# A change to a kernel

A Trainium2 kernel in raw Bass. Each change is traced through the code before it is run; then its result is given, and at the end why.

## The inputs

From the reference program:

~~~python
D_MODEL = 1024
BATCH = 1
SEQ = 256
DEPTH = 2
GRID_W = 64
CTX_LEN = 256
CONV_W = 256
CONV_K = 31
RET_HEADS = 6
RET_DK = 32
RET_DV = 64
RET_W = RET_HEADS * RET_DV
RET_CHUNK = 128
RET_GN_EPS = 1e-5
MLA_HEADS = 6
MLA_Q_RANK = 192
MLA_KV_RANK = 128
MLA_D_NOPE = 64
MLA_D_ROPE = 32
MLA_D_V = 64
MLA_W = MLA_HEADS * MLA_D_V
MLA_SCALE = (MLA_D_NOPE + MLA_D_ROPE) ** -0.5
Q_BLOCK = 128
MIX_W = CONV_W + RET_W + MLA_W
ROPE_DIM = 32
ROPE_PAIRS = ROPE_DIM // 4
ROPE_BASE = 10000.0
N_EXPERTS = 16
N_GROUPS = 4
EXPERTS_PER_GROUP = N_EXPERTS // N_GROUPS
TOP_K = 2
D_EXPERT = 256
EPS = 1e-6
IN_SIZES = (2 * CONV_W, RET_HEADS * RET_DK, RET_HEADS * RET_DK, RET_W, RET_W, RET_W,
            MLA_Q_RANK, MLA_KV_RANK, MLA_D_ROPE)
IN_COLS = 2 * CONV_W + 2 * RET_HEADS * RET_DK + 3 * RET_W + MLA_Q_RANK + MLA_KV_RANK + MLA_D_ROPE
kernel_name = "hymba_conv_retnet_mla_groupmoe_dit"
_drawn_inputs = setup_inputs
def setup_inputs(seed: int = 0) -> dict:
    key = jax.random.key(seed)
    ks = jax.random.split(key, 24)
    f32 = jnp.float32
    def nrm(k, shape, scale):
        return jax.random.normal(k, shape, f32) * scale
    D = D_MODEL
    return {
        "x": nrm(ks[0], (BATCH, SEQ, D), 1.0),
        "c": nrm(ks[1], (BATCH, D), 1.0),
        "ctx": nrm(ks[2], (BATCH, CTX_LEN, D), 1.0),
        "c_ctx": nrm(ks[3], (D,), 1.0),
        "ada_w": nrm(ks[4], (DEPTH, D, 6 * D), 0.5 * D ** -0.5),
        "ada_b": nrm(ks[5], (DEPTH, 6 * D), 0.02),
        "norm1_w": 1.0 + nrm(ks[6], (DEPTH, D), 0.05),
        "norm2_w": 1.0 + nrm(ks[7], (DEPTH, D), 0.05),
        "w_in": nrm(ks[8], (DEPTH, D, IN_COLS), D ** -0.5),
        "conv_dw": nrm(ks[9], (DEPTH, CONV_K, CONV_W), CONV_K ** -0.5),
        "conv_b": nrm(ks[10], (DEPTH, CONV_W), 0.02),
        "conv_ln_w": 1.0 + nrm(ks[11], (DEPTH, CONV_W), 0.05),
        "conv_ln_b": nrm(ks[12], (DEPTH, CONV_W), 0.02),
        "mla_q_norm_w": 1.0 + nrm(ks[13], (DEPTH, MLA_Q_RANK), 0.05),
        "mla_w_uq": nrm(ks[14], (DEPTH, MLA_Q_RANK, MLA_HEADS * (MLA_D_NOPE + MLA_D_ROPE)), MLA_Q_RANK ** -0.5),
        "mla_kv_norm_w": 1.0 + nrm(ks[15], (DEPTH, MLA_KV_RANK), 0.05),
        "mla_w_ukv": nrm(ks[16], (DEPTH, MLA_KV_RANK, MLA_HEADS * (MLA_D_NOPE + MLA_D_V)), MLA_KV_RANK ** -0.5),
        "w_out": nrm(ks[17], (DEPTH, MIX_W, D), MIX_W ** -0.5),
        "router_w": nrm(ks[18], (D, N_EXPERTS), D ** -0.5),
        "router_bias": nrm(ks[19], (N_EXPERTS,), 0.01),
        "moe_w_gate": nrm(ks[20], (DEPTH, N_EXPERTS, D, D_EXPERT), D ** -0.5),
        "moe_w_up": nrm(ks[21], (DEPTH, N_EXPERTS, D, D_EXPERT), D ** -0.5),
        "moe_w_down": nrm(ks[22], (DEPTH, N_EXPERTS, D_EXPERT, D), D_EXPERT ** -0.5),
        "final_norm_w": 1.0 + nrm(ks[23], (D,), 0.05),
    }
def setup_inputs(seed=0):
    import zlib
    import numpy as np
    out = dict(_drawn_inputs(seed))
    spreads = {}
    factors = {'conv_b': 8.0,
     'conv_ln_w': 2.747,
     'conv_ln_b': 5.76,
     'mla_q_norm_w': 8.0,
     'mla_kv_norm_w': 8.0}
    for name, (base, spread) in spreads.items():
        noise = np.random.default_rng([zlib.crc32(name.encode()), seed]).standard_normal(out[name].shape)
        drawn = base * np.exp(spread * noise) if base else spread * noise
        out[name] = __import__('jax').numpy.asarray(drawn.astype(out[name].dtype))
    for name, factor in factors.items():
        out[name] = (out[name] * factor).astype(out[name].dtype)
    return out
~~~

## The kernel

This version passes the check below. Parts that the changes do not touch are left out, as marked.

~~~python
from contextlib import ExitStack
import concourse.bass as bass
from concourse import mybir
P = 128
D = 1024
DEPTH = 2
SEQ = 256
NT = 4
KD = D // P
CONV_W, CONV_K = 256, 31
HEADS, RET_DK, RET_DV = 6, 32, 64
CHUNK_PAD = SEQ + CONV_K - 1
Q_RANK, KV_RANK, D_NOPE, D_ROPE, D_V = 192, 128, 64, 32, 64
D_QK = D_NOPE + D_ROPE
MLA_SCALE = float(D_QK) ** -0.5
N_EXPERTS, EPG, D_EXPERT = 16, 4, 256
N_GROUPS = N_EXPERTS // EPG
EPS, GN_EPS = 1e-6, 1e-5
QKW, VW = 2 * HEADS * RET_DK, HEADS * RET_DV
LATW = Q_RANK + KV_RANK + D_ROPE
BIG = 1e30
GROUP_SLOTS = 2 * P
SLOTS = (N_GROUPS + 1) * GROUP_SLOTS
SLOT_W = D + N_EXPERTS
F32 = mybir.dt.float32
BF16 = mybir.dt.bfloat16
ACT = mybir.ActivationFunctionType
ALU = mybir.AluOpType
AX_X = mybir.AxisListType.X
NQ = [4, 2]
QK_U, CONV_U, V_U, LAT_U, GF_U, GB_U = range(6)
UNIT_COLS = [(512, QKW), (0, 512), (896, VW), (2048, LATW), (1280, VW), (1664, VW)]
N_WSLOT = 3
SCALE_Q, SHIFT_Q, GATE_Q = 0, 1, 2
MOD_UNITS = [(SHIFT_Q, 0), (SHIFT_Q, 1), (SCALE_Q, 0), (SCALE_Q, 1), (GATE_Q, 0), (GATE_Q, 1)]
def gamma(h):
    return 1.0 - 2.0 ** (-5.0 - h)
def plan():
    units, mods, ends = [], [], []
    in_slot = [[] for _ in range(N_WSLOT)]
    for l in range(DEPTH):
        turning = []
        if l == 0:
            turning += [("ada", 0, 0, u) for u in range(4)]
# ... lines 45 to 51 stand in the diff
            units.append(unit)
        for slot, unit in [(c, ("out", l, c)) for c in range(2)] + \
                          [(2, ("ada", l + 1, 0, u)) for u in range(6) if l + 1 < DEPTH]:
            in_slot[slot].append(len(units))
            units.append(unit)
        ends.append(len(units))
        for a in range(2):
            for u, (q, half) in enumerate(MOD_UNITS):
                both = l == 0 or (a == 0 and q != GATE_Q)
                mods += [(l, a, u, s) for s in range(2 if both else 1)]
    return units, in_slot, ends, mods
def build(nc, dram, out):
    units, in_slot, layer_ends, mods = plan()
    unit_at = {u: n for n, u in enumerate(units)}
    mod_at = {m: n for n, m in enumerate(mods)}
    slot_at = {n: (j, ns.index(n)) for j, ns in enumerate(in_slot) for n in ns}
    ada_per_layer = 12
    def ada_at(l, a, u):
        return l * ada_per_layer + a * 6 + ((u + 2) % 6 if a else u)
    ada_by_experts = [min(ada_per_layer * (l + 1) + 6, ada_per_layer * DEPTH) for l in range(DEPTH)]
    group_passes = [N_GROUPS + (NQ[l] * P > 2 * GROUP_SLOTS - 1) for l in range(DEPTH)]
    def before(l, per):
        return sum(per[:l])
    with ExitStack() as ctx:
        def sb(name, shape, dt=F32):
            return ctx.enter_context(nc.sbuf_tensor(name, shape, dt))
        def sem(name):
            return ctx.enter_context(nc.semaphore(name))
        ps = ctx.enter_context(nc.psum_tensor("ps", [P, 8, 512], F32))
        wring = sb("wring", [P, N_WSLOT, 4096])
        x = sb("x", [P, NT, D])
        hT_buf = sb("hT_buf", [P, 4096])
        mod = sb("mod", [P, 3, 2, D])
        work1 = sb("work1", [P, 4096])
        decay = sb("decay", [P, 2, HEADS, SEQ])
        q_decay = sb("q_decay", [P, 2, 2, SEQ])
        k_decay = sb("k_decay", [P, 2, 2, HEADS])
        work2 = sb("work2", [P, 2176])
        convT = sb("convT", [P, 2, 512])
        tokens = sb("tokens", [P, 3 * NT * VW])
        v_mla = sb("v_mla", [P, NT, HEADS * D_V])
        o_mla = sb("o_mla", [P, NT, HEADS * D_V])
        stage = sb("stage", [P, 1536])
        tmp = sb("tmp", [P, 768])
        w_uq = sb("w_uq", [P, 2, HEADS * D_QK])
        w_ukv = sb("w_ukv", [P, HEADS * P])
        cqT = sb("cqT", [P, 2, 512])
        ckvT = sb("ckvT", [P, 512])
        sel = sb("sel", [P, 2, P])
        ident = sb("ident", [P, P])
        ones_mean = sb("ones_mean", [P, P])
        rope = sb("rope", [P, 2, 2, D_ROPE])
        router_w = sb("router_w", [P, KD, N_EXPERTS])
        c_raw = sb("c_raw", [P, 2, KD])
        c_pad = sb("c_pad", [P, KD, 32])
        conv_vec = sb("conv_vec", [P, 2, CONV_K + 3])
        dw = conv_vec[:, :, 0:CONV_K]
        q_norm = sb("q_norm", [P, 2])
        kv_norm = sb("kv_norm", [P, 1])
        eps_col = sb("eps_col", [P, 1])
        half_neg = sb("half_neg", [P, 12])
        rstd = sb("rstd", [P, NT])
        lat_sumsq = sb("lat_sumsq", [P, NT, 2])
        lat_rstd = sb("lat_rstd", [P, NT, 2])
        gn_mean = sb("gn_mean", [P, 2, 12])
        gn_rstd = sb("gn_rstd", [P, 2, 12])
        neg_max = sb("neg_max", [P, 2])
        prob_sum = sb("prob_sum", [P, NT, HEADS])
        aff = sb("aff", [P, NT, N_EXPERTS])
        r_bias = sb("r_bias", [P, N_EXPERTS])
        rank16 = sb("rank16", [P, N_EXPERTS])
        tri = sb("tri", [P, P])
        group_slot = sb("group_slot", [P, 2, N_GROUPS])
        slot_of = sb("slot_of", [P, NT], mybir.dt.uint32)
        ada_bias = sb("ada_bias", [P, 2, 512])
        gate_rows = sb("gate_rows", [P, 2, 512])
        flags = sb("flags", [1, 8], mybir.dt.int32)
# ... lines 129 to 197 left out
        s_ada_rows = sem("s_ada_rows")
        s_ada_bc = sem("s_ada_bc")
        s_mod = sem("s_mod")
# ... lines 201 to 305 left out
        PROJ_JOBS = [[(u, t) for u in (QK_U, V_U, LAT_U, GF_U, GB_U) for t in range(NT if u < GF_U else NQ[l])]
                     for l in range(DEPTH)]
        per_proj = [len(j) for j in PROJ_JOBS]
        def job_cols(l, u, t):
            unneeded = {QK_U: HEADS * RET_DK, LAT_U: Q_RANK}
# ... lines 311 to 330 left out
        def freed(n):
            kind, l = units[n][:2]
            if kind == "ada":
# ... lines 334 to 341 left out
        def _(sp):
            def load_unit(n):
# ... lines 344 to 352 left out
                if u[0] == "ada":
# ... lines 354 to 358 left out
                    if b >= 2:
                        sp.wait_ge(s_ada_rows, b - 1)
# ... lines 361 to 370 left out
            def load_norm_w(l, a):
                if a:
                    sp.wait_ge(s_score_ps, before(l + 1, per_attn))
                if l or a:
                    sp.wait_ge(s_mod, mod_at[(l if a else l - 1, 1 - a, 4, 0)])
# ... lines 376 to 442 left out
            for l in range(DEPTH):
# ... lines 444 to 449 left out
                for n in range(layer_ends[l - 1] if l else 0, layer_ends[l]):
# ... lines 451 to 458 left out
                    if units[n] == ("ada", l + 1, 0, 0) or (l == DEPTH - 1 and units[n] == ("out", l, 1)):
                        load_norm_w(l, 1)
                    if units[n] == ("ada", l + 1, 0, 1):
# ... lines 462 to 475 left out
                    if units[n] == ("in", 0, GB_U):
# ... lines 477 to 481 left out
                    if units[n] == ("ada", 0, 1, 1):
# ... lines 483 to 485 left out
            sp.wait_ge(s_mod, len(mods))
# ... lines 487 to 499 left out
        def _(pe):
            T = nc.tensor
            def modulate(l, a, u):
                n = ada_at(l, a, u)
                w_wait(pe, unit_at[("ada", l, a, u)])
                w = unit_view(unit_at[("ada", l, a, u)])
                if n >= 2:
                    pe.wait_ge(s_ada_rows, n - 1)
                for step in range(2):
                    for strip in range(4):
                        k = 2 * strip + step
                        last = T.matmul(ps[32 * strip:32 * strip + 32, (6 if a and u < 4 else 0) + n % 2, :], c_pad[:, k, :], w[:, k, :],
                                        start=(step == 0), stop=(step == 1),
                                        tile_position=(0, 32 * strip))
                last.then_inc(s_ada_part, 1)
            def broadcast(l, a, u):
                pe.wait_ge(s_ada_rows, ada_at(l, a, u) + 1)
                for s in range(2):
                    if (l, a, u, s) in mod_at:
                        b = mod_at[(l, a, u, s)]
                        if b >= 2:
                            pe.wait_ge(s_mod, b - 1)
# ... lines 522 to 534 left out
            def project_conv(l):
# ... lines 536 to 539 left out
                pe.wait_ge(s_ada_rows, l * ada_per_layer + (6 if l else 4))
                pe.wait_ge(s_mod, mod_at[(l, 0, 4, 0)])
# ... lines 542 to 547 left out
            def project(l, us, tiles=range(NT)):
                for i, (u, t) in enumerate(PROJ_JOBS[l]):
                    if u not in us or t not in tiles:
                        continue
                    j = before(l, per_proj) + i
                    cols = job_cols(l, u, t)
                    if u == QK_U:
                        pe.wait_ge(s_hT, 2 * (norm_base(l, 0) + t + 1))
                    n = unit_at[("in", l, u)]
                    if t == 0:
                        w_wait(pe, n)
                    w = unit_view(n)
                    if i >= 2:
                        pe.wait_ge(s_proj, j - 1)
                    for k in range(KD):
                        last = T.matmul(ps[:, 4 + j % 2, cols], hT[:, k, tok(t)], w[:, k, cols],
                                        start=(k == 0), stop=(k == KD - 1))
                    last.then_inc(s_proj_ps, 1)
            def transpose_qk(l):
                for t in range(NT):
                    if t < 2:
                        pe.wait_ge(s_qk_rope, 2 * l + t + 1)
                    else:
                        pe.wait_ge(s_proj, before(l, per_proj) + t + 1)
                        pe.wait_ge(s_qkT, 2 * (NT * l + t - 1))
                    for f, (c0, w) in enumerate(((0, 128), (128, 64), (192, 128), (320, 64))):
                        if f < 2 and t >= NQ[l]:
                            continue
                        last = T.transpose(ps[0:w, 6 + t % 2, f * P:(f + 1) * P], qk_tok[:, t, c0:c0 + w], ident[:, :])
                    last.then_inc(s_qkT_ps, 1)
            def transpose_latents(l):
                pe.wait_ge(s_qkT, 2 * NT * (l + 1))
                for t in range(NT):
                    pe.wait_ge(s_lat_norm, NT * l + t + 1)
                    if t >= 2:
                        pe.wait_ge(s_latT, lat_evacs(l, t - 1))
                    for f, (c0, w) in enumerate(((0, 96), (96, 96), (192, 128), (320, 32))):
                        if f < 2 and t >= NQ[l]:
                            continue
                        last = T.transpose(ps[0:w, 6 + t % 2, f * P:(f + 1) * P], lat_tok[:, t, c0:c0 + w], ident[:, :])
                    last.then_inc(s_latT_ps, 1)
            def retention(l, s):
                r0 = before(l, per_ret) + s * HEADS
                ahead = 4 if s == 0 else 2
                def scores(h0):
                    pair = (h0, h0 + 1)
                    for h in pair:
                        r = r0 + h
                        if s == 0 and h < 4:
                            pe.wait_ge(s_glu, 2 * (l + 1))
                            pe.wait_ge(s_sig, 2 * (l + 1))
                        elif s == 1 and h < 2:
                            pe.wait_ge((s_ccent, s_cstd)[h], (2 * (l + 1), l + 1)[h])
                        else:
                            pe.wait_ge(s_mask[0], r + 1 - ahead)
                            pe.wait_ge(s_mask[1], r + 1 - ahead)
                    for slot in range(2):
                        for h in pair:
                            q0, side = 32 * (h % 4), h // 4
                            last = T.matmul(ps[:, h % ahead, slot * SEQ:(slot + 1) * SEQ],
                                            qkT[q0:q0 + 32, 2 + side, tok(2 * s + slot)],
                                            qkT[q0:q0 + 32, side, s * SEQ:(s + 1) * SEQ], start=True, stop=True,
                                            tile_position=(q0, 0))
                            if slot == 1:
                                last.then_inc(s_ret_ps, 1)
                def sums(h):
                    r = r0 + h
                    at = h % 2 * SEQ
                    for f in range(2):
                        pe.wait_ge(s_mask[f], r + 1)
                    if s == 0:
                        side = h // 4
                        rows = (P, 64)[side]
                        for f in range(2):
                            T.matmul(ps[RET_DV * f:RET_DV * (f + 1), 4 + h // 2, at:at + SEQ],
                                     state[0:rows, h, f, :], q_state[0:rows, side, f, :],
                                     start=True, stop=False, tile_position=(0, RET_DV * f))
                    for n in range(2):
                        for f in range(2):
                            j = 1 - n if f else n
                            cols = tok(1 - f) if n else slice(0, SEQ)
                            last = T.matmul(ps[RET_DV * f:RET_DV * (f + 1), 4 + h // 2, at + cols.start:at + cols.stop],
                                            v_ret[:, 2 * s + j, h * RET_DV:(h + 1) * RET_DV], masked[r % 2][:, f, j, cols],
                                            start=(s == 1 and n == 0), stop=(n == 1), tile_position=(0, RET_DV * f))
                            if n == 1:
                                last.then_inc(s_ret_pv[f], 1)
                scores(0)
                if s == 0:
                    pe.wait_ge(s_state, HEADS * (l + 1))
                    pe.wait_ge(s_q_state, 2 * (l + 1))
                    scores(2)
                if s == 0:
                    pe.wait_ge(s_proj, before(l + 1, per_proj))
                    pe.wait_ge(s_latT, lat_evacs(l, NT))
                else:
                    pe.wait_ge(s_gn_y, 4 * (before(l, RET_PASSES) + s))
                for h in range(0, HEADS, 2):
                    if h + ahead < HEADS:
                        scores(h + ahead)
                    sums(h)
                    sums(h + 1)
            def context_state(l):
                pe.wait_ge(s_latT, lat_evacs(l, NT))
                pe.wait_ge(s_proj, before(l, per_proj) + 2 * NT)
                pe.wait_ge(s_k_state, 2 * (l + 1))
                for side, heads in enumerate((range(4), range(4, HEADS))):
                    for f in range(2):
                        for j in range(2):
                            for h in heads:
                                q0 = 32 * (h % 4)
                                last = T.matmul(ps[q0:q0 + 32, 7, (2 * side + f) * RET_DV:(2 * side + f + 1) * RET_DV],
                                                k_state[:, f, j, 32 * h:32 * h + 32], v_ret[:, 2 + j, h * RET_DV:(h + 1) * RET_DV],
                                                start=(j == 0), stop=(j == 1), tile_position=(0, q0))
                last.then_inc(s_state_ps, 1)
            def turn_retention(l, s):
                g = before(l, RET_PASSES) + s
                pe.wait_ge(s_retT, 3 * (g + 1))
                for i in range(2):
                    for h in range(HEADS):
                        bank, c0 = RET_BANKS[i][h // 4]
                        c0 += h % 4 * P
                        last = T.transpose(ps[:, bank, c0:c0 + P], retT[:, h, tok(i)], ident[:, :])
                    last.then_inc(s_retT_ps, 1)
            def conv_mean(l):
                for f in range(2):
                    pe.wait_ge(s_mask[f], before(l, per_ret) + HEADS)
                pe.wait_ge(s_taps, 2 * CONV_K * (l + 1))
                for c in range(2):
                    last = T.matmul(ps[:, 0, 0:NQ[l] * P], ones_mean[:, :], acc[:, c, 0:NQ[l] * P],
                                    start=(c == 0), stop=(c == 1))
                last.then_inc(s_cmean_ps, 1)
            def conv_var(l):
                pe.wait_ge(s_csq, 2 * (l + 1))
                for c in range(2):
                    last = T.matmul(ps[:, 1, 0:NQ[l] * P], ones_mean[:, :], conv_sq[:, c, 0:NQ[l] * P],
                                    start=(c == 0), stop=(c == 1))
                last.then_inc(s_cvar_ps, 1)
            def mla_job(l, i):
                job = MLA_JOBS[l][i]
                j = before(l, per_mla) + i
                bank = 2 + j % 2
                if i >= 2:
                    pe.wait_ge(s_mla_sb, j - 1)
                if job[0] == "k":
                    h = job[1]
                    last = T.matmul(ps[0:D_NOPE, bank, :], w_ukv[:, h * P:h * P + D_NOPE], ckvT[:, :],
                                    start=True, stop=True)
                elif job[0] == "v":
                    vs = w_ukv[:, :].rearrange("p (h n) -> p h n", h=HEADS)[:, :, D_NOPE:]
                    last = T.matmul(ps[:, bank, 0:HEADS * D_V], ckvT[:, tok(job[1])], vs, start=True, stop=True)
                else:
                    _, t, half = job
                    for k in range(2):
                        last = T.matmul(ps[:, bank, 0:288], cqT[0:96, k, tok(t)],
                                        w_uq[0:96, k, half * 288:(half + 1) * 288], start=(k == 0), stop=(k == 1))
                last.then_inc(s_mla_ps, 1)
            def transpose_q(l, t):
                i = before(l, NQ) + t
                if t < 2:
                    pe.wait_ge(s_q_rope, 2 * l + t + 1)
                else:
                    pe.wait_ge(s_mla_sb, before(l, per_mla) + 10 + 2 * (t + 1))
                if t == 0:
                    pe.wait_ge(s_cstd, l + 1)
                    for f in range(2):
# ... lines 713 to 719 left out
            def attention(l):
# ... lines 721 to 744 left out
                def values(i):
# ... lines 746 to 751 left out
                    if t >= 2 and h == 0:
                        pe.wait_ge(s_ada_rows, ada_per_layer * (l + 1) - (3 - t))
# ... lines 754 to 758 left out
                for i in range(len(items)):
# ... lines 760 to 764 left out
                    if i in MODULATE_AT[l]:
                        if i == MODULATE_AT[l][0]:
                            pe.wait_ge(s_gn_y, 4 * before(l + 1, RET_PASSES))
                        modulate(l, 1, MODULATE_AT[l].index(i))
                values(len(items) - 1)
            def project_out(l):
                i0 = before(l, NQ)
                pe.wait_ge(s_mod, mod_at[(l, 1, 4, 0)])
# ... lines 773 to 786 left out
                for t in range(NQ[l]):
                    pe.wait_ge(s_oT, 2 * (i0 + t + 1))
                    for c in range(2):
# ... lines 790 to 799 left out
                        if l + 1 < DEPTH and 1 <= i <= 6:
                            modulate(l + 1, 0, i - 1)
# ... lines 802 to 825 left out
            def experts(l):
# ... lines 827 to 915 left out
                        waiting["gu1"] += 1
                    for p in range(1, len(order)):
                        up(g, items, order[p])
                        if p < 4 and g < N_GROUPS - 1:
                            slot_round(g + 1, p)
                        turn(g, items, order[p - 1])
                        if p >= 2:
                            down(g, items, order[p - 2])
                    down(g, items, order[-2])
                    if waiting["dn"]:
                        pe.drain().then_inc(s_dn_used, waiting["dn"])
                        waiting["dn"] = 0
                    assert not waiting["gu0"] and not waiting["gu1"]
                def finish(g):
                    turn(g, WHOLE, 7)
                    down(g, WHOLE, 7)
                def settle():
                    pe.drain().then_inc(s_dn_used, waiting["dn"])
                    waiting["dn"] = 0
                pe.wait_ge(s_mod, mod_at[(l + 1, 0, 4, 0)] if l + 1 < DEPTH else len(mods))
                pe.wait_ge(s_flags, l + 1)
                for r in range(4):
                    slot_round(0, r)
                for g in range(N_GROUPS):
                    up(g, WHOLE, 0)
                    if g < N_GROUPS - 1:
                        slot_round(g + 1, 0)
                    if g:
                        finish(g - 1)
                    second = pe.value_load(flags[0:1, g:g + 1], min_val=0, max_val=1)
                    carried = dict(waiting)
                    with pe.If(second > 0):
                        body(g, WHOLE)
                    waiting.update(carried)
                    with pe.Else():
                        body(g, SHORT)
                finish(N_GROUPS - 1)
                settle()
                if group_passes[l] > N_GROUPS:
                    over = pe.value_load(flags[0:1, 4:5], min_val=0, max_val=1)
                    with pe.If(over > 0):
                        for r in range(4):
                            slot_round(N_GROUPS, r)
                        up(N_GROUPS, WHOLE, 0)
                        body(N_GROUPS, WHOLE)
                        finish(N_GROUPS)
                        settle()
                    with pe.Else():
                        for sem, n in ((s_up_ps, 8), (s_heT_ps, 8), (s_y_ps, 8), (s_slotT_ps, 4),
                                       (s_gu_used[0], EPG), (s_gu_used[1], EPG), (s_dn_used, EPG)):
                            pe.drain().then_inc(sem, n)
            pe.wait_ge(s_cond, 16 * N_COND)
            pe.wait_ge(s_cpad, 2)
            pe.wait_ge(s_ones, 1)
            for u in range(4):
                modulate(0, 0, u)
                if u:
                    broadcast(0, 0, u - 1)
            broadcast(0, 0, 3)
            pe.wait_ge(s_x, 16 * N_X)
            for l in range(DEPTH):
                if l:
                    for c in range(2):
                        pe.wait_ge(s_y[c], groups_before(l))
                transpose_h(l, 0, [0])
                for t in range(NT):
                    if t + 1 < NT:
                        transpose_h(l, 0, [t + 1])
                    project(l, (QK_U,), [t])
                project_conv(l)
                project(l, (V_U,))
                pe.wait_ge(s_glu, 2 * (l + 1))
                pe.wait_ge(s_sig, 2 * (l + 1))
                if l == 0:
                    modulate(l, 0, 4)
                    modulate(l, 0, 5)
                transpose_qk(l)
# ... lines 993 to 1001 stand in the diff
                retention(l, 0)
                conv_mean(l)
                turn_retention(l, 0)
                pe.wait_ge(s_small, 16 * N_SMALL * (l + 1))
                pe.wait_ge(s_uq, 16 * (l + 1))
                for i in range(10):
                    mla_job(l, i)
                conv_var(l)
                if RET_PASSES[l] == 2:
                    retention(l, 1)
                    turn_retention(l, 1)
                for i in range(4):
                    mla_job(l, 10 + i)
                for t in range(NQ[l]):
                    transpose_q(l, t)
                    if t + 2 < NQ[l]:
                        mla_job(l, 14 + 2 * t)
                        mla_job(l, 15 + 2 * t)
                attention(l)
                pe.wait_ge(s_pT, before(l + 1, per_attn))
                for u in range(4):
                    broadcast(l, 1, u)
                pe.wait_ge(s_mla_out, before(l + 1, NQ))
                project_out(l)
                route(l)
                for u in (4, 5):
                    broadcast(l, 1, u)
                if l + 1 < DEPTH:
                    for u in range(4):
                        broadcast(l + 1, 0, u)
                experts(l)
        @block.scalar
        def _(act):
            S = nc.scalar
            steps = [0]
            def chain(ins):
                steps[0] += 1
                ins.then_inc(s_act, 1)
                act.wait_ge(s_act, steps[0])
            for dst, src in (
                (c_raw[:, 0, :], dram["c"][0].rearrange("(p k) -> p k", k=KD)),
                (c_raw[:, 1, :], dram["c_ctx"].rearrange("(p k) -> p k", k=KD)),
                (sel[:, :, :], dram["const_sel"]),
            ):
                act.dma_start(dst, src).then_inc(s_cond, 16)
            def square_sums(l, a, tiles):
                for t in tiles:
                    i = norm_base(l, a) + t
                    if not (l or a):
                        act.wait_ge(*((s_ctx, 16) if t >= 2 else (s_x, 16 * N_X)))
                    if a:
                        act.wait_ge(s_x1, 2 * (before(l, NQ) + t + 1))
                    elif l:
                        act.wait_ge(s_x2, before(l - 1, NQ) + t + 1)
                    if i:
                        act.wait_ge(s_sumsq, i)
                    S.activation(square_junk, x[:, t, :], ACT.Square, accum_out=rstd[:, t:t + 1]).then_inc(s_sumsq, 1)
            def copy_hT(l, a, tiles):
                for t in tiles:
                    i = norm_base(l, a) + t
                    for b in range(2):
                        act.wait_ge(s_hT_ps, 2 * i + b + 1)
                        if a and t >= 2:
                            act.wait_ge(s_logit_ps, before(l, NQ) + t - 1)
                        dst = h2T[:, t % 2, 4 * b:4 * b + 4, :] if a else hT[:, 4 * b:4 * b + 4, tok(t)]
                        S.activation(dst, ps[:, 6 + b, :].rearrange("p (k n) -> p k n", k=4),
                                     ACT.Copy).then_inc(s_hT, 1)
            def project(l, us, tiles=range(NT)):
                dst = {QK_U: qk_tok, V_U: v_ret, LAT_U: lat_tok}
                for i, (u, t) in enumerate(PROJ_JOBS[l]):
                    if u not in us or t not in tiles:
                        continue
                    j = before(l, per_proj) + i
                    cols = job_cols(l, u, t)
                    act.wait_ge(s_proj_ps, j + 1)
                    if u == LAT_U and t == 0:
                        act.wait_ge(s_k_state, 2 * (l + 1))
                    got = ps[:, 4 + j % 2, cols]
                    if u in dst:
                        S.activation(dst[u][:, t, cols], got, ACT.Copy).then_inc(s_proj, 1)
                    else:
                        S.activation(gate_act[:, u - GF_U, t, :], got, ACT.Silu).then_inc(s_proj, 1)
                    if u == LAT_U:
                        act.wait_ge(s_proj, j + 1)
                        if NT * l + t:
                            act.wait_ge(s_lat_sq, NT * l + t)
                        if t < NQ[l]:
                            chain(S.activation(junk, lat_tok[:, t, 0:Q_RANK], ACT.Square,
                                               accum_out=lat_sumsq[:, t, 0:1]))
                        S.activation(junk[:, 0:KV_RANK], lat_tok[:, t, Q_RANK:Q_RANK + KV_RANK], ACT.Square,
                                     accum_out=lat_sumsq[:, t, 1:2]).then_inc(s_lat_sq, 1)
# ... lines 1093 to 1261 left out
            for l in range(DEPTH):
                square_sums(l, 0, range(NT))
                copy_hT(l, 0, [0])
                for t in range(NT):
                    if t + 1 < NT:
                        copy_hT(l, 0, [t + 1])
                    project(l, (QK_U,), [t])
# ... lines 1269 to 1271 left out
                project(l, (V_U,))
                copy_qkT(l)
                project(l, (LAT_U, GF_U, GB_U))
# ... lines 1275 to 1307 left out
        def _(dve):
# ... lines 1309 to 1314 left out
            def rows(l, a, u):
                n = ada_at(l, a, u)
                dve.wait_ge(s_ada_part, n + 1)
                dve.wait_ge(s_bias[n % 2], 16 * (n // 2 + 1))
                V.tensor_tensor(mod_rows(l, a, u), ps[:, (6 if a and u < 4 else 0) + n % 2, :], ada_bias[:, n % 2, :],
                                ALU.add).then_inc(s_ada_rows, 1)
            def bcast(l, a, u):
                q, half = MOD_UNITS[u]
                for s in range(2):
                    if (l, a, u, s) not in mod_at:
                        continue
                    b = mod_at[(l, a, u, s)]
                    dve.wait_ge(s_ada_bc, b + 1)
                    dst = mod[:, q, s, half * 512:(half + 1) * 512]
                    if q == SCALE_Q:
                        dve.wait_ge(s_normw, 16 * (2 * l + a + 1))
                        V.scalar_tensor_tensor(out=dst, in0=ps[:, 2 + b % 2, :], scalar=1.0,
                                               in1=norm_w[:, half * 512:(half + 1) * 512],
                                               op0=ALU.add, op1=ALU.mult).then_inc(s_mod, 1)
                    else:
                        V.tensor_copy(dst, ps[:, 2 + b % 2, :]).then_inc(s_mod, 1)
            def scale_tiles(l, a, tiles):
                dve.wait_ge(s_mod, mod_at[(l, a, 4, 0)])
# ... lines 1338 to 1469 left out
            def attention(l):
# ... lines 1471 to 1497 left out
                for i in range(len(items)):
# ... lines 1499 to 1506 left out
                    if i in MODULATE_AT[l]:
# ... lines 1508 to 1513 left out
                        rows(l, 1, u)
                finish(len(items) - 1)
            def residual(l):
                dve.wait_ge(s_oT_ps, 2 * before(l + 1, NQ))
                for t in range(NQ[l]):
                    for c in range(2):
# ... lines 1520 to 1527 left out
                        if l + 1 < DEPTH and 1 <= i <= 6:
                            rows(l + 1, 0, i - 1)
# ... lines 1530 to 1615 left out
                    gg = groups_before(l) + g
                    i = 8 * gg + k
                    if items is SHORT and k == 6:
                        dve.drain().then_inc(s_he, 4)
                    dve.wait_ge(s_silu, i + 1)
                    if ended(gg, items, k, 2) > 0:
                        dve.wait_ge(s_heT_ps, ended(gg, items, k, 2))
                    col = D + EPG * g + e
                    gate = over_gate[:, c, e:e + 1] if g == N_GROUPS else slot_tok[:, g % 2, c, col:col + 1]
                    V.scalar_tensor_tensor(out=he_buf[:, i % 2, :], in0=silu_buf[:, i % 2, :], scalar=gate,
                                           in1=ps[:, i % 2, D_EXPERT:2 * D_EXPERT], op0=ALU.mult, op1=ALU.mult).then_inc(s_he, 1)
                def rows_out(g, c):
                    gg = groups_before(l) + g
                    dve.wait_ge(s_y_ps, 8 * gg + 8 - c)
                    if gg:
                        dve.wait_ge(s_y_out[c], 16 * gg)
                    V.tensor_copy(y_moe[:, c, :], ps[:, 4 + 2 * c:6 + 2 * c, :].rearrange("p b n -> p (b n)")).then_inc(s_y[c], 1)
                def body(g, items):
                    for k in list(items)[1:]:
                        hidden(g, items, k)
                    if items is WHOLE:
                        rows_out(g, 1)
                    else:
                        dve.drain().then_inc(s_y[1], 1)
                dve.wait_ge(s_flags, l + 1)
                for g in range(N_GROUPS):
                    for c in range(2):
                        dve.wait_ge(s_slot[g % 2][c], 16 * (2 * l + g // 2 + 1))
                    hidden(g, WHOLE, 0)
                    if g:
                        rows_out(g - 1, 0)
                    second = dve.value_load(flags[0:1, g:g + 1], min_val=0, max_val=1)
                    with dve.If(second > 0):
                        body(g, WHOLE)
                    with dve.Else():
                        body(g, SHORT)
                rows_out(N_GROUPS - 1, 0)
                if group_passes[l] > N_GROUPS:
                    over = dve.value_load(flags[0:1, 4:5], min_val=0, max_val=1)
                    with dve.If(over > 0):
                        dve.wait_ge(s_over_slot, 32)
                        cols = slot_tok[:, 0, :, D:SLOT_W].rearrange("p c (g e) -> p c e g", g=N_GROUPS)
                        V.tensor_reduce(over_gate, cols, AX_X, ALU.add).then_inc(s_over_gate, 1)
                        dve.wait_ge(s_over_gate, 1)
                        hidden(N_GROUPS, WHOLE, 0)
                        body(N_GROUPS, WHOLE)
                        rows_out(N_GROUPS, 0)
                    with dve.Else():
                        dve.drain().then_inc(s_he, 8)
                        for c in range(2):
                            dve.drain().then_inc(s_y[c], 1)
            def combine(l):
                for t in range(NQ[l]):
                    dve.wait_ge(s_back[t], 16 * (l + 1))
                    chain(V.tensor_tensor(y_back[:, t, :], y_back[:, t, :], mod[:, GATE_Q, t // 2, :], ALU.mult))
                    V.tensor_tensor(x[:, t, :], x[:, t, :], y_back[:, t, :], ALU.add).then_inc(s_x2, 1)
                    if t and l + 1 < DEPTH:
                        scale_tiles(l + 1, 0, [t - 1])
                if l + 1 < DEPTH:
                    scale_tiles(l + 1, 0, [NT - 1])
            for u in range(4):
                rows(0, 0, u)
                if u:
                    bcast(0, 0, u - 1)
            bcast(0, 0, 3)
            dve.wait_ge(s_x, 16 * N_X)
            scale_tiles(0, 0, range(NT))
            for l in range(DEPTH):
                dve.wait_ge(s_const, 16 * N_CONST)
                rope_qk(l)
                keys_for_state(l)
                glu(l)
                if l:
                    dve.wait_ge(s_x2, before(l, NQ))
                for u in (4, 5):
                    if l == 0:
                        rows(l, 0, u)
# ... lines 1693 to 1701 stand in the diff
                if RET_PASSES[l] == 2:
                    masks(l, 1)
                conv_scale(l)
                for t in range(2):
                    rope_q(l, t)
                if RET_PASSES[l] == 2:
                    for stage in range(2):
                        groupnorm(l, 0, stage)
                attention(l)
                for u in range(4):
                    bcast(l, 1, u)
                residual(l)
                route(l)
                dve.wait_ge(s_x1, 2 * before(l + 1, NQ))
                for u in (4, 5):
                    bcast(l, 1, u)
                if l + 1 < DEPTH:
                    dve.wait_ge(s_h, norm_base(l, 1) + NQ[l])
                    for u in range(4):
                        bcast(l + 1, 0, u)
                experts(l)
                combine(l)
            dve.wait_ge(s_normw, 16 * (2 * DEPTH + 1))
            for t in range(2):
                i = norm_base(DEPTH, 0) + t
                dve.wait_ge(s_rstd, i + 1)
                V.scalar_tensor_tensor(out=h_tok[:, i % 2, :], in0=x[:, t, :], scalar=rstd[:, t:t + 1],
                                       in1=norm_w, op0=ALU.mult, op1=ALU.mult).then_inc(s_final, 1)
        @block.gpsimd
        def _(pool):
            G = nc.gpsimd
            steps = [0]
            def chain(ins):
                steps[0] += 1
                ins.then_inc(s_pool, 1)
                pool.wait_ge(s_pool, steps[0])
            def inverse_root(v, n, eps):
                w = v.shape[-1]
                chain(G.tensor_scalar(v, v, 1.0 / n, eps, ALU.mult, ALU.add))
                return G.tensor_tensor(v, v, half_neg[:, 0:w], ALU.pow)
            def norm(l, a, tiles, shift=True):
                for t in range(tiles + (1 if shift else 0)):
                    if t < tiles:
                        pool.wait_ge(s_sumsq, norm_base(l, a) + t + 1)
                        inverse_root(rstd[:, t:t + 1], D, EPS).then_inc(s_rstd, 1)
                    if shift and t:
                        i = norm_base(l, a) + t - 1
                        pool.wait_ge(s_scaled, i + 1)
                        h = h_tok[:, i % 2, :]
                        G.tensor_tensor(h, h, mod[:, SHIFT_Q, (t - 1) // 2, :], ALU.add).then_inc(s_h, 1)
            def dispatch(l):
                pool.wait_ge(s_gates, l + 1)
                pool.wait_ge(s_filled, 16 * (SLOTS // P + 2))
                for t in range(NQ[l]):
                    pool.indirect_dma_start(out=slots, out_offset=bass.IndirectOffsetOnAxis(ap=slot_of[:, t:t + 1], axis=0),
                                            in_=h2[:, t, :], in_offset=None).then_inc(s_scattered, 16)
                def store(g, c):
                    gg = groups_before(l) + g
                    pool.wait_ge(s_y[c], gg + 1)
                    r0 = (2 * g + c) * P
                    pool.dma_start(y_slots[r0:r0 + P, :], y_moe[:, c, :]).then_inc(s_y_out[c], 16)
                def skip(g, c):
                    gg = groups_before(l) + g
                    pool.wait_ge(s_y[c], gg + 1)
                    r0 = (2 * g + c) * P
                    pool.dma_start(y_slots[r0:r0 + 1, 0:N_EXPERTS], y_moe[0:1, c, 0:N_EXPERTS]).then_inc(s_y_out[c], 16)
                pool.wait_ge(s_flags, l + 1)
                for g in range(N_GROUPS):
                    if l:
                        second = pool.value_load(flags[0:1, g:g + 1], min_val=0, max_val=1)
                        with pool.If(second > 0):
                            store(g, 1)
                        with pool.Else():
                            skip(g, 1)
                    else:
                        store(g, 1)
                    store(g, 0)
# ... lines 1779 to 1801 left out
            for l in range(DEPTH):
# ... lines 1803 to 1806 left out
                pool.wait_ge(s_mod, mod_at[(l, 0, 4, 0)])
# ... lines 1808 to 1837 left out
def _constants():
# ... lines 1839 to 1854 left out
    for h in range(HEADS):
        rows = slice(32 * (h % 4), 32 * (h % 4) + 32)
        q_decay[rows, h // 4, 0] = gamma(h) ** i
        q_decay[rows, h // 4, 1] = gamma(HEADS - 1 - h) ** (SEQ - i)
# ... lines 1859 to 1893 left out
~~~

## The check

Each version is built for the chip and then run in the instruction-level simulator with its race detector on. The run must end, and the outputs must be finite and agree with the reference within bounds. A version can fail by a data race, a semaphore race, a deadlock, NaN or inf, wrong values, a read of memory that it has not written, or a refusal by the build. The simulator fills memory that was never written with NaN and refuses most reads of bytes that still belong to an earlier tile. The race detector takes semaphore waits and drains, with what follows from them, as order. Queue order serves between TensorE's matmuls and transposes, except in the row-tile case below; on another engine it does not order a compute instruction's write after an earlier compute instruction's read, whatever the distance. It also counts as data races, when nothing orders them, two engines on one PSUM bank and 32-partition quadrant, reads included; two matmuls from different row tiles of one tiling mode into one bank and quadrant; and two Pool instructions in which different Q7 cores both read or both write the same 16 partitions, the cores being counted from each operand's start partition. A wait on an engine's compute instruction covers its earlier compute instructions. Most reads of SBUF or PSUM bytes last written under another tensor's name are refused, padding included.

## Change 1, to the kernel above

~~~diff
--- before.py
+++ after.py
@@ -45,7 +45,7 @@
         turning += [("in", l, u) for u in (QK_U, CONV_U, V_U)]
         if l == 0:
             turning += [("ada", 0, 0, u) for u in (4, 5)]
-        turning += [("in", l, LAT_U)] + [("ada", l, 1, u) for u in (4, 5)] + [("in", l, u) for u in (GF_U, GB_U)]
+        turning += [("in", l, LAT_U), ("ada", l, 1, 4), ("in", l, GF_U), ("ada", l, 1, 5), ("in", l, GB_U)]
         turning += [("ada", l, 1, u) for u in range(4)]
         for i, unit in enumerate(turning):
             in_slot[i % N_WSLOT].append(len(units))
@@ -993,9 +993,10 @@
                 broadcast(l, 0, 4)
                 broadcast(l, 0, 5)
                 project(l, (LAT_U,))
-                for u in (4, 5):
-                    modulate(l, 1, u)
-                project(l, (GF_U, GB_U))
+                modulate(l, 1, 4)
+                project(l, (GF_U,))
+                modulate(l, 1, 5)
+                project(l, (GB_U,))
                 transpose_latents(l)
                 pe.wait_ge(s_const, 16 * N_CONST)
                 context_state(l)
@@ -1693,9 +1694,9 @@
                 for u in (4, 5):
                     bcast(l, 0, u)
                 queries_for_state(l)
-                for u in (4, 5):
-                    rows(l, 1, u)
+                rows(l, 1, 4)
                 norm_latents(l)
+                rows(l, 1, 5)
                 taps(l)
                 masks(l, 0)
                 conv_centre(l)
~~~

### Trace

1. Hunks, in order.
 - `plan()`: after `("in", l, LAT_U)` the units become ada(l,1,4), GF, ada(l,1,5), GB. Before, both ada units came ahead of GF. This touches the `wring` slots, the load order on the SP queue and the per-slot counts.
 - PE: `modulate(l, 1, 5)` moves behind `project(l, (GF_U,))`. This touches PSUM banks 0 and 1 and `s_ada_part`, with the `s_proj_ps` jobs unchanged.
 - DVE: `rows(l, 1, 5)` moves from before `norm_latents(l)` to after it. This touches PSUM bank `n % 2`, `ada_bias`, `s_ada_rows` and `s_lat_norm`.

2. Ring slots, layer 0.
 - `turning` is ada u0-3 at i=0..3, QK 4, CONV 5, V 6, ada(0,0,4) 7, ada(0,0,5) 8, LAT 9, ada(0,1,4) 10, GF 11, ada(0,1,5) 12, GB 13, ada(0,1,0..3) 14..17.
 - With `i % N_WSLOT`, LAT is in slot 0, ada14 in 1, GF in 2, ada15 in 0, GB in 1, and then slots 2, 0, 1, 2.
 - GF follows ada(0,0,5) in slot 2, ada15 follows LAT in slot 0, and GB follows ada14 in slot 1.
 - The PE consumes LAT, ada14, GF, ada15, GB, which is the load order. Each previous occupant is consumed earlier on the PE than the newcomer, so no ring cycle arises there.
 - `slot_at` and `unit_at` are rebuilt from the same list, so the load counts follow.
 - In layer 1 LAT is i=3, ada14 4, GF 5, ada15 6, GB 7: slots 0, 1, 2, 0, 1, again consistent.
 - The body of `freed` is mostly left out. It reads `kind, l = units[n][:2]`, so it starts from the unit's name and not its position.

3. Do the SP hooks move? The printed ones are keyed by name: `("in", 0, GB_U)` stays at index 13 and `("ada", 0, 1, 1)` at 15. Both keep their places.

4. Could the bias loads deadlock?
 - `if b >= 2: sp.wait_ge(s_ada_rows, b - 1)`.
 - `ada_at(0,1,4)` = 6 + (6 % 6) = 6, and `ada_at(0,1,5)` = 7. These wait for 5 and 6 rows, which rows(0,0,4) and rows(0,0,5) supply.
 - ada(0,1,0) has n=8 and waits for 7, which is rows(0,1,4). ada(0,1,1) has n=9 and waits for 8, which is now reached only after `norm_latents`.
 - So SP stalls at ada(0,1,1) until `norm_latents` ends. Its body is left out. LAT and GB are loaded ahead of that point, and the latents' sums come from ACT's `s_lat_sq`. No printed line makes `norm_latents` need a later SP load, so no cycle is shown.

5. Does the PE hang at `modulate(l,1,5)`?
 - n=7 waits `s_ada_rows` >= 6, which rows(0,0,5) meets. In layer 1 n=19 waits for 18, which rows(1,0,5), issued in the residual, meets.
 - `project(l, (GF_U,))` waits `s_proj` j-1 from ACT, whose job order LAT, GF, GB is unchanged.
 - On DVE, `rows(l,1,5)` waits `s_ada_part` >= 8, which comes from a modulate that does not wait for `norm_latents`. No hang closes here.

6. Banks of the moved pair.
 - In `modulate`, `(6 if a and u < 4 else 0) + n % 2` gives bank 0 for u=4 (n=6 or 18) and bank 1 for u=5 (n=7 or 19).
 - The matmuls write 32-partition strips, all four quadrants in total.
 - `rows` reads `ps[:, (6 if a and u < 4 else 0) + n % 2, :]`, that is bank 1, all 128 partitions and 512 columns, on VectorE.
 - Between the two, `s_ada_part` orders the read after the write.

7. Who writes bank 1 next, and is it ordered after that read?
 - After `project(l, (GB_U,))` the PE runs `transpose_latents` (banks 6 and 7), `context_state` (bank 7), then `retention(l, 0)`.
 - Its `scores(0)` has `ahead = 4` and pair (0, 1), and writes `ps[:, h % ahead, ...]`: bank 0 for h=0 and bank 1 for h=1, all 128 partitions.
 - For s == 0 and h < 4 the only waits there are `pe.wait_ge(s_glu, 2 * (l + 1))` and `pe.wait_ge(s_sig, 2 * (l + 1))`. Both were already met before `transpose_qk`. They say nothing about `rows(l,1,5)`, because `glu(l)` runs earlier on DVE.
 - The `s_state` and `s_q_state` waits come only after `scores(0)`.

8. Is there another edge from DVE? The PE waits between `modulate(l,1,5)` and `scores(0)` are these.
 - `s_proj`, incremented by ACT's project.
 - `s_qkT`, for the query and key transposes, which concern earlier work.
 - `s_lat_norm` >= `NT * l + t + 1`.
 - `s_latT`, the evacuations of the latents.
 - `s_const`, raised by DMAs.
 - `s_k_state`, which ACT's project also waits for before its first LAT copy.

 Only `s_lat_norm` comes from DVE near this point.
 - Before the change DVE ran rows(l,1,4), rows(l,1,5), `norm_latents`. Seeing `s_lat_norm` at 4(l+1) therefore covered both reads.
 - After the change DVE runs rows(l,1,4), `norm_latents`, rows(l,1,5). The last `s_lat_norm` increment now precedes the bank 1 read. It still covers the bank 0 read of u=4, so h=0 stays ordered.

9. Could `s_latT` carry the order?
 - Its producer is left out. The DVE calls in the diff's context go `norm_latents`, `rows`, `taps`, `masks`, `conv_centre`, with no latent copy by name between the read and `masks`.
 - ACT shows `copy_qkT` among its copies and has further left-out lines after its projections, where the latent copies would fit. Such a copy must follow `s_latT_ps`, not `s_ada_rows`, for its data.
 - The next PE waits on `s_ada_rows` >= 8 lie in `broadcast(l, 1, 5)` and in the later modulates, all after `scores(0)`.
 - The SP bias load that waits for 8 rows feeds units which the PE meets only in attention.
 - No printed line gives an ordering path.

10. The consequence.
 - VectorE's read of bank 1 and the matmul of `scores(0)` for h=1 (row tile `tile_position=(32, 0)`, output on all partitions) touch the same bank and all four quadrants without order.
 - The Trainium skill's PSUM page says that two engines on one bank and quadrant at once raise a collision and are not arbitrated. It also says semaphores must guard by bank.
 - In time DVE may well finish first, since the PE still has transposes and context sums to run. A detector that counts only semaphores and drains does not credit that.
 - In layer 1 the same pair, n=19 and h=1, has the same gap.

11. Other places, briefly.
 - `mod_rows(l, 1, 5)` is read by `broadcast`, which waits `s_ada_rows` for `ada_at + 1` = 8, so the later write is still covered.
 - `ada_bias[:, 1, :]` is reloaded for n=9 only after 8 rows, so it is safe.
 - Row order on DVE stays n=6 and then 7, so the `s_ada_rows` counts keep their meaning.
 - No operand's shape or dtype changes, so nothing new arises for the build.

12. Weighing.
 - The ring, the counts and the waits keep their consistency, and no deadlock appears in the printed lines.
 - The one fault is the lost cover of `s_lat_norm` over the bank 1 read in `rows(l, 1, 5)`, against `scores(0)` for h=1. It is met first in layer 0.
 - The doubt is whether an unseen line in the latents' evacuation restores the order. The forecast is a data race on PSUM bank 1.

Verdict before the run: it fails with a data race (chance of passing: 10 in 100).

### Result

The version failed with a data race.

~~~text
PsumBankConflict: PSUM bank conflict (core 0): PE WRITE(ps) and the earlier DVE READ(ps) both use PSUM bank 1, partitions 0-31, and nothing orders them: the earlier instruction is DVE instruction #54 and engine PE is only synchronized with DVE instructions through #53.
Prior Instruction I-6888 : DVE TensorTensor wait:S[s_bias1]>=64 out=[dt.float32@gate_rows_set+512:[[1024, 128], [1, 512]]] in=[dt.float32@ps_set+512:[[4096, 128], [1, 512]], dt.float32@ada_bias_set+512:[[1024, 128], [1, 512]]] op=AluOpType.add  update:S[s_ada_rows]++1
Current Instruction I-1050 :  PE Matmult out=[dt.float32@ps_set+512:[[4096, 128], [1, 256]]] in=[dt.float32@work1_set+131072:[[4096, 32], [1, 256]], dt.float32@work1_set+132096:[[4096, 32], [1, 128]]] start_tensor_calc=True stop_tensor_calc=True tile_size=(32, 128) tile_position=(32, 0) 
~~~

## Trying a fix

Steps 7 and 8 found this. DVE #54 is `rows(0, 1, 5)` reading bank 1; PE is synchronized through #53 only, and its matmul at (32, 0) is h=1 of `scores(0)`. The PE must wait for `s_ada_rows` through n=7, and n=19 in layer 1.

~~~diff
--- before.py
+++ after.py
@@ -1001,4 +1001,5 @@
                 pe.wait_ge(s_const, 16 * N_CONST)
                 context_state(l)
+                pe.wait_ge(s_ada_rows, ada_at(l, 1, 5) + 1)
                 retention(l, 0)
                 conv_mean(l)
~~~

The PE waits for 8 rows in layer 0 and 20 in layer 1, so both reads of banks 0 and 1 precede `scores(0)`. Those rows need `modulate(l, 1, 5)`, its bias and `norm_latents`, none of which needs retention by the printed lines; the message shows #54 was reached in layer 0. The later row n=8 needs a modulate behind the wait, so the count is stable. A hidden fault in left-out ring code remains the main risk. Chance of passing: 90 in 100.

The patched version passed the check.

The run confirms the added wait and that it closes no deadlock in either layer; the patched version was not run on a chip. It cures the fault and keeps the whole change. It gives up the overlap of the bank 1 read with `scores(0)` for h=0, which uses bank 0. "The PE must wait for `s_ada_rows`" is too strong: `rows(l, 1, 5)` back ahead of `norm_latents(l)` would likely also restore an order, through `s_lat_norm`. That was not run, and it rests on the left-out body of `norm_latents`.

## Why change 1 failed

The deciding rule, from the check and the Trainium skill's PSUM page, is that two engines on one bank and quadrant need an order. Before the change the read stood ahead of `norm_latents(l)`, so the `s_lat_norm` wait in `transpose_latents` likely covered it; that semaphore's producer is left out. The page says such overlap raises `PSUM_COLLISION` and spoils reads, so the hazard exists on a chip; whether the timing would overlap there is not run.

The trace in hindsight. The trace's forecast was right, by the right cause; steps 7 and 8 decided it.

Step 8 is false where it says "The PE waits between `modulate(l,1,5)` and `scores(0)` are these": the list omits `w_wait(pe, n)`, which `project(l, (GB_U,))` calls at t == 0. The message shows that this wait does not order the read either. Step 1 names banks 0 and 1 for the moved `modulate(l, 1, 5)`; it writes bank 1 alone, as step 6 has it.

Steps 8 and 9 rested on left-out lines, the producers of `s_lat_norm` and `s_latT`. The message settles that neither covers the read. That step 4's stall on `norm_latents` closes no cycle is supported by the patched version, which keeps that order and passed. The layer 1 instance in step 10 was not reached as a fault in the failing version; the added wait covers it as well, since it stands in the loop over the layers.

To carry over. When a PSUM read is moved past the work whose semaphore the next writer of that bank waits on, list the waits that the writer's engine passes before that write and check that an order from the moved read to the write still follows from one of them, directly or through another engine.
